# A change to a kernel

A Trainium2 kernel in raw Bass. Each change is traced through the code before it is run; then its result is given, and at the end why.

## The inputs

From the reference program:

~~~python
D_MODEL = 1024
BATCH = 1
SEQ = 1024
DEPTH = 1
CTX_LEN = 256
GRID_W = 64
CHUNK = 128
RET_HEADS = 4
RET_QK_DIM = 128
RET_V_DIM = 128
RET_WIDTH = RET_HEADS * RET_V_DIM
GMLP_GROUPS = 4
GMLP_GROUP_DIM = 128
GMLP_WIDTH = GMLP_GROUPS * GMLP_GROUP_DIM
MIX_WIDTH = RET_WIDTH + GMLP_WIDTH
IN_COLS = 4 * RET_WIDTH + 2 * GMLP_WIDTH
D_FF = 2816
N_MOD = 9
ROPE_BASE = 10000.0
EPS = 1e-6
kernel_name = "hybrid_retention_gmlp_macaron_dit"
_drawn_inputs = setup_inputs
def setup_inputs(seed: int = 0) -> dict:
    key = jax.random.key(seed)
    ks = jax.random.split(key, 20)
    f32 = jnp.float32
    nrm = lambda k, s, sc: jax.random.normal(k, s, f32) * sc
    base_rate = np.log(-np.log(1.0 - 2.0 ** (-5.0 - np.arange(RET_HEADS)))).astype(np.float32)
    ret_decay = jnp.asarray(base_rate)[None, None, :] + nrm(ks[12], (DEPTH, 2, RET_HEADS), 0.05)
    return {
        "x": nrm(ks[0], (BATCH, SEQ, D_MODEL), 1.0),
        "c": nrm(ks[1], (BATCH, D_MODEL), 1.0),
        "ctx": nrm(ks[2], (BATCH, CTX_LEN, D_MODEL), 1.0),
        "c_ctx": nrm(ks[3], (D_MODEL,), 1.0),
        "w_ada": nrm(ks[4], (DEPTH, D_MODEL, N_MOD * D_MODEL), 0.02),
        "b_ada": nrm(ks[5], (DEPTH, N_MOD * D_MODEL), 0.02),
        "norm_g": 1.0 + nrm(ks[6], (DEPTH, 3, D_MODEL), 0.02),
        "ffn1_w1": nrm(ks[7], (DEPTH, D_MODEL, 2 * D_FF), D_MODEL ** -0.5),
        "ffn1_w2": nrm(ks[8], (DEPTH, D_FF, D_MODEL), D_FF ** -0.5),
        "w_in": nrm(ks[9], (DEPTH, D_MODEL, IN_COLS), D_MODEL ** -0.5),
        "ret_decay": ret_decay,
        "gmlp_ws": nrm(ks[10], (DEPTH, GMLP_GROUPS, CHUNK, CHUNK), 0.5 * CHUNK ** -0.5),
        "gmlp_bs": 1.0 + nrm(ks[11], (DEPTH, GMLP_GROUPS, CHUNK), 0.02),
        "w_out": nrm(ks[13], (DEPTH, MIX_WIDTH, D_MODEL), MIX_WIDTH ** -0.5),
        "ffn2_w1": nrm(ks[14], (DEPTH, D_MODEL, 2 * D_FF), D_MODEL ** -0.5),
        "ffn2_w2": nrm(ks[15], (DEPTH, D_FF, D_MODEL), D_FF ** -0.5),
        "final_g": 1.0 + nrm(ks[16], (D_MODEL,), 0.02),
    }
def setup_inputs(seed=0):
    import zlib
    import numpy as np
    out = dict(_drawn_inputs(seed))
    spreads = {}
    factors = {}
    for name, (base, spread) in spreads.items():
        noise = np.random.default_rng([zlib.crc32(name.encode()), seed]).standard_normal(out[name].shape)
        drawn = base * np.exp(spread * noise) if base else spread * noise
        out[name] = __import__('jax').numpy.asarray(drawn.astype(out[name].dtype))
    for name, factor in factors.items():
        out[name] = (out[name] * factor).astype(out[name].dtype)
    return out
~~~

## The kernel

This version passes the check below. Parts that the changes do not touch are left out, as marked.

~~~python
from collections import namedtuple
from contextlib import ExitStack
import numpy as np
import concourse.bass as bass
from concourse import mybir
ALU = mybir.AluOpType
ACT = mybir.ActivationFunctionType
F32 = mybir.dt.float32
F32R = mybir.dt.float32r
P = 128
D = 1024
KT = D // P
# ... lines 13 to 18 left out
NMOD = 9
# ... lines 20 to 23 left out
UC = 256
N_ADA = NMOD * D // UC
# ... lines 26 to 30 left out
MIX_UNITS = ([("ctx", "ck", 0), ("ctx", "ck", 1), ("ctx", "cv", 0), ("ctx", "cv", 1)]
             + [("lat", a, p) for p in range(2) for a in ("k", "q", "v")]
             + [("lat", a, p) for a in ("g", "vg", "u") for p in range(2)]
             + [("out", tb, p) for tb in range(2) for p in range(4)])
# ... lines 35 to 38 left out
BLOCKS = [(1, 0, CTX), (0, 0, TB), (0, TB, TB)]
# ... lines 40 to 45 left out
ADA_CTX = 20
ADA_SUMS = (15, 14, 14, 14) + (11,) * 7 + (9, 12, 12, 12, 13)
NRING = 6
ADA_PERIODS = {14 + i: ADA_CTX + i for i in range(8)}
ADA_STEPS = tuple(range(ADA_CTX + 8, N_ADA))
NM = 7
A0, B_, A1, D_ = 0, 1, 7, 6
HALF = NF // 2
STEPS = NM * HALF
NSLOT = 6
MAJOR = 4
# ... lines 57 to 62 stand in the diff
ORDER1 = (0, 1, 6, 2, 3, 4, 5)
def mixer_fills():
    fills, late = [], []
    for i, (kind, a, p) in enumerate(MIX_UNITS):
        if kind == "ctx":
            fills.append((i, a, p, 0))
        elif kind == "out":
            fills += [(i, "out", a, 2 * p + t) for t in range(2)]
        elif a in ("v", "vg"):
            fills += [(i, a, p, j) for j in range(4)]
            if a == "v":
# ... lines 74 to 80 left out
        else:
            for n in range(4):
                t, tb = (n % 2, n // 2) if (a, p) in (("k", 0), ("u", 1)) else (n // 2, n % 2)
                fills.append((i, a, 2 * p + t, tb))
                if a == "u":
                    fills.append((i, "mixed", 2 * p + t, tb))
# ... lines 87 to 89 left out
FILLS = mixer_fills()
FILL = {(name, a, b): n for n, (_, name, a, b) in enumerate(FILLS)}
LAST_FILL = [max(n for n, f in enumerate(FILLS) if f[0] == i and f[1] in (a, kind)) for i, (kind, a, _) in enumerate(MIX_UNITS)]
# ... lines 93 to 97 left out
Block = namedtuple("Block", ("wraw wsum wh wl m p1 u2 u3 c11 c12 c22 g2 g1 fp fyd"))
# ... lines 99 to 106 left out
def layer(nc, x, ctx, c2, ada_units, w_units, w2_units, b_ada, norm_g, final_g, decay, ws, bs, cosine, sine, consts, powers, ident, out):
# ... lines 108 to 115 left out
    with stack:
# ... lines 117 to 130 left out
        WR = keep("WR", [P, 2, KT, UC], F32)
        WH = keep("WH", [P, 2, KT, UC], F32R)
        WL = keep("WL", [P, 2, KT, UC], F32R)
# ... lines 134 to 145 left out
        NEGH = keep("NEGH", [P, 32], F32)
# ... lines 147 to 219 left out
        SLOTS = []
# ... lines 221 to 227 left out
        PS = [stack.enter_context(nc.psum_tensor(f"PS{b}", [P, 512], F32)) for b in range(8)]
        ST_BANK, RB_BANK = PS[6], PS[7]
        sem = lambda name: stack.enter_context(nc.semaphore(name))
        s_c = sem("c_loaded")
        s_const = sem("const_loaded")
        s_cst = sem("decay_consts_loaded")
        s_rope = sem("rope_loaded")
        s_gw = sem("gmlp_weights_loaded")
        s_x = [sem(f"x_loaded{b}") for b in range(3)]
        s_first = [sem(f"ada_loaded{j}") for j in range(8)]
# ... lines 238 to 245 stand in the diff
        s_awh = sem("ada_high_done")
        s_awl = sem("ada_low_done")
        s_rows = sem("ada_rows_copied")
        s_asum = sem("ada_sum_chain")
        s_col = sem("ada_columns_ready")
        s_mods = sem("mods_done")
        s_coef = sem("coefficients_ready")
        s_lg = sem("log_decay_ready")
        s_sq = sem("squares_done")
        s_acc = sem("squares_added")
# ... lines 256 to 287 left out
        s_chain = sem("vector_chain")
        def block_semaphores(f):
            one = lambda name: sem(f"block{f}_{name}")
            some = lambda name, n: [one(f"{name}{i}") for i in range(n)]
            return Block(wraw=one("unit_loaded"), wsum=one("weight_sums_ready"),
# ... lines 293 to 296 left out
                         g1=one("silu_first_half_done"), fp=some("gated_ready", 2), fyd=one("down_added"))
        BS = [block_semaphores(f) for f in range(2)]
# ... lines 299 to 317 left out
        def release(n):
            _, name, a, b = FILLS[n]
# ... lines 320 to 331 left out
        def split_high(n):
            return (WH, WL)[ADA_SPLIT.index(n)][:, 0]
# ... lines 334 to 349 left out
        def tokens(t, b):
            _, t0, n = BLOCKS[b]
# ... lines 352 to 356 left out
        def weight_block(m, raw=None):
            raw = WR[:, 0] if raw is None else raw
# ... lines 359 to 380 left out
        def latent_places(a):
            if a in ADA_STEPS:
                i = a - ADA_STEPS[0]
# ... lines 384 to 412 left out
        def _(sp):
            sp.dma_start(CIN[:, :, :], c2).then_inc(s_c, 16)
            def unit(source, slot):
                sp.dma_start(WR[:, slot], source).then_inc(s_raw[slot], 16)
# ... lines 417 to 427 left out
            def tokens_in(b):
                _, t0, n = BLOCKS[b]
# ... lines 430 to 450 left out
            sp.wait_ge(s_lo[1], 1)
            unit(first_source(2), 1)
            for p in range(NF):
                b = p + 3
                if b < FIRST_UNITS:
                    sp.wait_ge(s_lo[(b + 1) % 2], (p + 1) // 2 + 1)
# ... lines 457 to 463 left out
            def feed_forward(f, at_step):
                (s_wraw, s_wl, s_m, s_fp) = (BS[f].wraw, BS[f].wl, BS[f].m, BS[f].fp)
                def block_unit(source):
                    sp.dma_start(WR[:, 0], source).then_inc(s_wraw, 16)
# ... lines 468 to 494 left out
                def latent_unit(a):
                    if a in ADA_STEPS[:2]:
                        sp.wait_ge(s_m[1], NF)
                    elif a in ADA_STEPS:
# ... lines 499 to 518 left out
                if f == 0:
                    sp.wait_ge(s_lo[0], FIRST_UNITS // 2)
# ... lines 521 to 524 left out
                else:
                    sp.wait_ge(s_cat, 16)
                    sp.dma_start(RAW1[:, :, :], source(1)).then_inc(s_raw1, 16)
                    sp.wait_ge(s_lo[0], unit_count(22))
# ... lines 529 to 552 left out
                for s in range(6, STEPS):
# ... lines 554 to 557 left out
                    if f == 0 and s % 8 == 6 and s // 8 < len(ADA_STEPS):
                        latent_unit(ADA_STEPS[s // 8])
            def mixer_loads(s):
                if s == 12:
                    sp.wait_ge(BS[0].m[4], NF)
                    sp.wait_ge(s_spill, 16)
                    sp.dma_start(XC[:, :, :], spill).then_inc(s_spill, 16)
                if s == 16:
                    sp.wait_ge(BS[0].wl, weights_done(0, NF - 1, 5))
                    unit(w_units[mix_unit(0)], 0)
                if s == 18:
                    sp.wait_ge(BS[0].fp[0], NF)
                    unit(w_units[mix_unit(1)], 1)
                if s == 60:
                    sp.wait_ge(s_lo[0], unit_count(0))
                    unit(w_units[mix_unit(2)], 0)
            feed_forward(0, mixer_loads)
            for i in range(2, len(MIX_UNITS)):
                if i > 2:
                    sp.wait_ge(s_lo[i % 2], unit_count(i - 2))
                    unit(w_units[mix_unit(i)], i % 2)
                if i == 2:
                    sp.wait_ge(BS[0].fyd, 4 * NM)
# ... lines 581 to 584 left out
                    sp.dma_start(SIN[:, :], sine).then_inc(s_rope, 16)
                if i == MIX_ADA:
                    sp.wait_ge(s_fill, FILL["yscale", HEADS - 1, 1] + 1)
                    sp.dma_start(WST[:, :, :], ws).then_inc(s_gw, 16)
                    sp.dma_start(BB[:, :, :], bs).then_inc(s_gw, 16)
            feed_forward(1, lambda s: None)
            stores = [(0, 0, 4), (0, 4, 8), (1, 0, 2), (1, 2, 4), (1, 4, 6), (1, 6, 7), (1, 7, 8)]
            for b, k, end in stores:
                sp.wait_ge(s_hf, 8 * J[3, b + 1] + end)
                sp.dma_start(out.rearrange("(k p) t -> p k t", p=P)[:, k:end, b * TB:(b + 1) * TB],
                             OUT[b][:, k:end, :]).then_inc(s_out, 16)
# ... lines 596 to 602 stand in the diff
                pool.wait_ge(s_hi, count)
                for k in range(0, KT, 2):
                    if step is not None:
                        pool.wait_ge(s_rl, step + k + 1)
                    ins = pool.tensor_tensor(WL[:, slot, k:k + 2], WR[:, slot, k:k + 2], WH[:, slot, k:k + 2].bitcast(F32),
                                             ALU.subtract)
                ins.then_inc(s_lo[slot], 1)
            def power(dst, src, ready, count, done):
                pool.wait_ge(ready, count)
                n = src.shape[-1]
                pool.tensor_tensor(dst, src, NEGH[:, 0:n], ALU.pow).then_inc(done, 1)
# ... lines 614 to 616 left out
            def norm_low(place, b, first=0, last=KT):
                _, hh, hl = streams(b)
                j = J[place, b]
                for k in range(first, last):
                    pool.wait_ge(s_hh, 8 * j + k + 1)
                    pool.tensor_tensor(tokens(hl, b)(k), modulated_tile(place, b, k), tokens(hh, b)(k).bitcast(F32),
                                       ALU.subtract).then_inc(s_hl, 1)
            def feed_forward(f):
                s_wh, s_wl, s_fp = BS[f].wh, BS[f].wl, BS[f].fp
                def low_part(slot, src, count):
                    pool.wait_ge(s_wh, count)
                    pool.tensor_tensor(WVL[:, slot], src, WVH[:, slot].bitcast(F32), ALU.subtract).then_inc(s_wl, 1)
                def weight_low(g, m, raw=None):
                    low_part(weight_slot(f, g, m), weight_block(m, raw), weights_done(f, g, m))
                def token_low(v, k):
                    high, low = token_block((3, 2, 4, 5)[v], k)
                    pool.wait_ge(s_vh[v], 4 * f + k + 1)
                    pool.tensor_tensor(low, token_sum(v)[:, k, :], high.bitcast(F32), ALU.subtract).then_inc(s_vl[v], 1)
                def gated_sums(g):
# ... lines 636 to 639 left out
                    if g >= HALF:
                        pool.wait_ge(s_trl, 16 * (HALF * f + g - HALF + 1))
                        pool.tensor_tensor(TBF[:, 0, :], first, TBF[:, 0, :], ALU.subtract).then_inc(s_ts, 1)
# ... lines 643 to 647 left out
                    if g < HALF:
                        pool.tensor_tensor(TBF[:, 2, :], first, second, ALU.subtract).then_inc(s_ts, 1)
                    else:
                        pool.tensor_tensor(TBF[:, 2, :], second, TBF[:, 1, :], ALU.subtract).then_inc(s_ts, 1)
                def weight_pair_sums(j):
# ... lines 653 to 655 left out
                    pool.tensor_tensor(s3, a11, a21, ALU.subtract).then_inc(s_w2s, 1)
# ... lines 657 to 659 left out
                    pool.tensor_tensor(a11, a21, a11, ALU.subtract).then_inc(s_w2s, 1)
                    pool.wait_ge(s_w2s, n + 3)
                    pool.tensor_tensor(a12, a12, a11, ALU.subtract).then_inc(s_w2s, 1)
                if f:
                    for n, slot in enumerate(DIRECT):
                        low_part(slot, direct_block(n), n + 1)
# ... lines 666 to 670 left out
                    for m in ORDER1[5:]:
                        weight_low(1, m, RAW1)
                else:
                    weight_low(1, 0)
                    pool.wait_ge(s_yb, NF)
                    for m in ORDER[1:]:
                        weight_low(1, m)
                for k in range(4):
                    token_low(3, k)
                for g in range(NF):
# ... lines 681 to 687 stand in the diff
            norm_rsqrt(0, 2)
            feed_forward(0)
            norm_rsqrt(1, 0)
            pool.wait_ge(s_w2st, 16 * HALF)
            pool.wait_ge(s_col, ADA_STEPS[0])
            pool.wait_ge(s_tst, sums_stored(0, NF - 1))
            low(0, 37)
            for k in range(KT):
                pool.wait_ge(s_hh, 8 * J[1, 0] + k + 1)
                pool.tensor_tensor(HCL[:, k, :], XC[:, k, :], HCH[:, k, :].bitcast(F32), ALU.subtract).then_inc(s_hl, 1)
# ... lines 698 to 716 left out
            def cat_low(n):
# ... lines 718 to 720 left out
                pool.tensor_tensor(HL[:, k, t0:t0 + TB], src, HH[:, k, t0:t0 + TB].bitcast(F32),
                                   ALU.subtract).then_inc(s_catl[0], 1)
# ... lines 723 to 747 left out
            feed_forward(1)
# ... lines 749 to 762 left out
        def _(act):
            def high(slot, raw_count):
                act.wait_ge(s_raw[slot], raw_count)
                act.activation(WH[:, slot], WR[:, slot], ACT.Copy).then_inc(s_hi, 1)
# ... lines 767 to 777 left out
            def norm_high(place, b, first=0, last=KT):
                _, hh, _ = streams(b)
# ... lines 780 to 835 left out
            def feed_forward(f, at_step):
                (s_wraw, s_wsum, s_wh, s_wl, s_m, s_p1, s_u2, s_u3, s_c11, s_c12, s_c22, s_g2, s_g1, s_fp, s_fyd) = BS[f]
                def high_part(slot, src):
                    act.activation(WVH[:, slot], src, ACT.Copy).then_inc(s_wh, 1)
# ... lines 840 to 873 left out
                def ring_high(s):
                    r = s % NSLOT
                    raw, _, high_part = SLOTS[r]
# ... lines 877 to 958 left out
            def last_added(f, n):
                act.wait_ge(BS[f].fyd, n)
            def mixer_opening(s):
                if s == 16:
                    act.wait_ge(s_spill, 32)
                    act.wait_ge(BS[0].m[5], NF)
                    for k in range(KT):
                        square(1, 0, k)
                if s == 20:
                    act.wait_ge(BS[0].c12, NF - 1)
                    act.wait_ge(BS[0].fp[1], NF)
# ... lines 970 to 994 left out
                if s == 74:
                    for k in range(4):
                        square(1, 2, k)
            feed_forward(0, mixer_opening)
            for k in range(KT):
                if k % 2 == 0:
                    last_added(0, 24 + k // 2 + 1)
                    square(1, 2, 4 + k // 2)
                token_modulated(1, 1, k)
                norm_high(1, 1, k, k + 1)
# ... lines 1005 to 1011 stand in the diff
            mix_high(5)
            def early_high(slot, src):
                act.activation(WVH[:, slot], src, ACT.Copy).then_inc(BS[1].wh, 1)
            def second_high(m):
                if m > 1:
                    act.wait_ge(BS[1].wsum, 4)
                early_high(weight_slot(1, 1, m), weight_block(m, RAW1))
            act.wait_ge(s_cst, 16)
            for dh in range(8):
                c0 = C_XIF if dh < 4 else C_XIB
# ... lines 1022 to 1029 left out
            for n, (i, name, a, b) in enumerate(FILLS):
# ... lines 1031 to 1074 left out
                if (name, a, b) == ("out", 1, 4):
                    act.wait_ge(BS[1].wraw, 16)
                    for n, slot in enumerate(DIRECT):
                        early_high(slot, direct_block(n))
# ... lines 1079 to 1092 left out
                        final_square(4 + k, 0, 4 + k, 16 + k + 1)
                    if s == 70:
                        final_square(8 + k, 0, k, 20 + k + 1)
            feed_forward(1, final_squares)
            for k in range(4):
                final_square(12 + k, 1, 4 + k, 24 + k + 1)
        @block.vector
        def _(dve):
            chain = [0]
            def link(ins):
                chain[0] += 1
# ... lines 1104 to 1109 stand in the diff
                ring = sq.shape[1]
                dve.wait_ge(s_sq, 8 * j + k + 1)
                if k == 0:
                    if j:
                        dve.wait_ge(s_st, j)
                    ins = dve.tensor_copy(acc[:, 0:n], sq[:, 0, 0:n])
                else:
                    dve.wait_ge(s_acc, 8 * j + k)
                    ins = dve.tensor_tensor(acc[:, 0:n], acc[:, 0:n], sq[:, k % ring, 0:n], ALU.add)
                ins.then_inc(s_acc, 1)
# ... lines 1120 to 1142 left out
            def split_low(n):
                dve.wait_ge(s_awh, ADA_SPLIT.index(n) + 1)
                dve.tensor_tensor(AWL[n][:, :, :], AW[n][:, :, :], split_high(n).bitcast(F32), ALU.subtract).then_inc(s_awl, 1)
            def ada_mods(n):
                a, ps = ADA_ORDER[n], PS[ADA_PE.index(n) % 4] if n in ADA_PE else None
                src = PS[6][:, 16 + 4 * (n % 4):20 + 4 * (n % 4)] if ps is None else ps[:, UC:UC + 4]
                dve.wait_ge(s_col, n + 1)
                dve.tensor_tensor(MODS[:, bass.ts(a, 2), :], src.rearrange("p (t s) -> p t s", t=2), BA[:, bass.ts(a, 2), :],
                                  ALU.add).then_inc(s_mods, 1)
            def ctx_mods(a):
                c = 16 + 4 * (a % 4)
                dve.tensor_tensor(MODS[:, bass.ts(a, 2), :], PS[6][:, c:c + 4].rearrange("p (t s) -> p t s", t=2),
                                  BA[:, bass.ts(a, 2), :], ALU.add).then_inc(s_mods, 1)
            def latent_mods(a):
                c, (_, _, bank) = 16 + 2 * (a % 8), latent_places(a)
                dve.wait_ge(s_col, a + 1)
                dve.tensor_tensor(MODS[:, bass.ts(a, 2), 0], bank[:, c:c + 2], BA[:, bass.ts(a, 2), 0],
                                  ALU.add).then_inc(s_mods, 1)
                if a == 23:
                    gate(1)
                if a == 31:
                    gain(2)
                if a == N_ADA - 1:
                    gate(2)
            def gain(place):
                n = 1 if place == 2 else 2
                dve.wait_ge(s_mods, 4 * (3 * place + 2))
# ... lines 1170 to 1173 left out
            def gate(place):
                n = 1 if place else 2
                dve.wait_ge(s_mods, 4 * (3 * place + 3))
# ... lines 1177 to 1179 left out
            def first_gain(i):
                dve.wait_ge(s_mods, 2 * i + 2)
# ... lines 1182 to 1185 left out
            def ada_sum(n):
                j, k, v = n // 16, n % 16 // 2, n % 2
                a = ADA_DVE[j] if j < len(ADA_DVE) else 8 + j - len(ADA_DVE)
                if n % 16 == 0:
                    dve.wait_ge(s_first[a % 8], load_count(a))
                    if j >= 3:
                        e = j - 3
                        dve.wait_ge(s_col, 1 + (ADA_DVE[e] if e < len(ADA_DVE) else 8 + e - len(ADA_DVE)))
# ... lines 1194 to 1200 left out
            def latent_sums(a, half):
                sums, links = sums_count(a - 1), 15 * sums_count(ADA_CTX - 1) + 6 * (a - ADA_CTX)
                unit, acc, _ = latent_places(a)
                if half == 0:
                    dve.wait_ge(s_first[a % 2], latent_load_count(a))
                    if a in ADA_STEPS:
                        dve.wait_ge(BS[0].m[1], NF)
                    elif a > ADA_CTX + 1:
                        dve.wait_ge(s_col, a - 1)
# ... lines 1210 to 1221 left out
            def block_low(b):
                slot = (b + 1) % 2
                dve.wait_ge(s_hi, b + 1)
                dve.tensor_tensor(WL[:, slot], WR[:, slot], WH[:, slot].bitcast(F32), ALU.subtract).then_inc(s_lo[slot], 1)
            dve.wait_ge(s_cs, 2)
            dve.tensor_tensor(CSS[:, :, 2:4], CS[:, :, :], CSS[:, :, 0:2].bitcast(F32), ALU.subtract).then_inc(s_cs, 1)
# ... lines 1228 to 1243 left out
            ada_rows(5)
            dve.wait_ge(s_rb, J[0, 0] + 1)
            for k in range(4):
                scaled(0, 0, k)
            ada_mods(3)
            first_gain(1)
            split_low(7)
            for k in range(4, KT):
                scaled(0, 0, k)
            ada_rows(6)
# ... lines 1254 to 1264 stand in the diff
                    dve.wait_ge(s_hh, 8 * j + k + 1)
                    dve.tensor_tensor(tokens(HL, b)(k), modulated_tile(0, b, k), tokens(HH, b)(k).bitcast(F32),
                                      ALU.subtract).then_inc(s_hl, 1)
            def token_sums(v, reads):
                dst, a, b = ((B11, B12, B11), (B22, B22, B11), (B12, B22, B12), (B21, B21, B22))[v]
                for k in range(4):
                    reads(k)
                    dve.tensor_tensor(dst[:, k, :], a[:, k, :], b[:, k, :], ALU.subtract).then_inc(s_v[v], 1)
            for p in range(NF):
                block_low(p + 1)
                if p and ada_units_done(p - 2) > ada_units_done(p - 3):
                    dve.wait_ge(s_col, ada_units_done(p - 2))
# ... lines 1277 to 1318 left out
            def feed_forward(f, at_step):
                (s_wraw, s_wsum, s_wh, s_wl, s_m, s_p1, s_u2, s_u3, s_c11, s_c12, s_c22, s_g2, s_g1, s_fp, s_fyd) = BS[f]
                def weight_sums(g, between=lambda n: None):
                    a11, a12, a22 = weight_block(0), weight_block(1), weight_block(5)
                    s1, s2, s3, s4 = weight_block(3), ST[:, 1], ST[:, 0], ST[:, 2]
                    dve.tensor_tensor(s3, a11, s1, ALU.subtract).then_inc(s_wsum, 1)
# ... lines 1325 to 1329 left out
                    dve.tensor_tensor(s2, s1, a11, ALU.subtract).then_inc(s_wsum, 1)
                    dve.wait_ge(s_wsum, 4 * g - 1)
                    dve.tensor_tensor(s4, a12, s2, ALU.subtract).then_inc(s_wsum, 1)
                def weight_low(g, m):
                    dve.wait_ge(s_wh, weights_done(f, g, m))
                    dve.tensor_tensor(WVL[:, m], weight_block(m), WVH[:, m].bitcast(F32), ALU.subtract).then_inc(s_wl, 1)
# ... lines 1336 to 1371 left out
                def ring_low(s):
                    raw, low_part, high_part = SLOTS[s % NSLOT]
                    dve.wait_ge(s_rh, STEPS * f + s + 1)
                    dve.tensor_tensor(low_part, raw, high_part.bitcast(F32), ALU.subtract).then_inc(s_rl, 1)
                def block_period(g, q):
# ... lines 1377 to 1391 left out
                    if a is not None:
                        latent_mods(a)
# ... lines 1394 to 1397 left out
                def token_low(v, k):
                    high, low = token_block((3, 2, 4, 5)[v], k)
                    dve.wait_ge(s_vh[v], 4 * f + k + 1)
                    dve.tensor_tensor(low, token_sum(v)[:, k, :], high.bitcast(F32), ALU.subtract).then_inc(s_vl[v], 1)
                if f:
# ... lines 1403 to 1407 left out
                    for k in range(4):
                        dve.wait_ge(s_hf, 8 * j + k + 1)
                        dve.tensor_tensor(B11[:, k, :], B12[:, k, :], B11[:, k, :], ALU.subtract).then_inc(s_v[0], 1)
# ... lines 1411 to 1413 left out
                    for k in range(4):
                        high, low = token_block(6, k)
                        dve.wait_ge(s_hh, 8 * j + 4 + k + 1)
                        dve.tensor_tensor(low, B22[:, k, :], high.bitcast(F32), ALU.subtract).then_inc(s_bl, 1)
                    for k in range(4):
                        dve.wait_ge(s_hl, 8 * j + k + 1)
                        dve.wait_ge(s_v[0], 4 * f + k + 1)
                        dve.tensor_tensor(B12[:, k, :], B22[:, k, :], B12[:, k, :], ALU.subtract).then_inc(s_v[2], 1)
                    for k in range(4):
                        dve.wait_ge(s_v[2], 4 * f + k + 1)
                        dve.wait_ge(s_bl, k + 1)
                        dve.tensor_tensor(B22[:, k, :], B22[:, k, :], B11[:, k, :], ALU.subtract).then_inc(s_v[1], 1)
                    dve.wait_ge(s_wl, weights_done(f, 1, ORDER1[2]))
                    for m in (2, 3):
                        dve.wait_ge(s_wh, weights_done(f, 1, m))
                        dve.tensor_tensor(WVL[:, SLOT1[m]], weight_block(m, RAW1), WVH[:, SLOT1[m]].bitcast(F32),
                                          ALU.subtract).then_inc(s_wl, 1)
                    for k in range(4):
                        dve.wait_ge(s_v[1], 4 * f + k + 1)
                        dve.tensor_tensor(B21[:, k, :], B21[:, k, :], B22[:, k, :], ALU.subtract).then_inc(s_v[3], 1)
# ... lines 1434 to 1441 left out
                else:
# ... lines 1443 to 1448 left out
                    dve.wait_ge(s_lo[1], FIRST_UNITS // 2 + 1)
# ... lines 1450 to 1477 left out
            def down_added(f, i, first=0, last=4):
                half, t = EVICT[i]
                for d in range(first, last):
                    dve.wait_ge(s_step, product_end(f, i) - (3 - d if i == NM - 1 else 0))
                    xv = X[:, 4 * half + d, t * TB:(t + 1) * TB]
                    dve.scalar_tensor_tensor(xv, PS[down_banks(i)[d]][:, :], GATE[:, 2 * f, 4 * half + d, 0:1], xv,
                                             ALU.mult, ALU.add).then_inc(BS[f].fyd, 1)
            def mixer_opening(s):
                if s % HALF == 3 and s > HALF:
                    down_added(0, s // HALF - 1)
                if s >= 10 and (s - 10) // 8 < len(ADA_STEPS) and s % 8 in (2, 5):
                    latent_sums(ADA_STEPS[(s - 10) // 8], s % 8 == 5)
                if s == 22:
# ... lines 1491 to 1496 stand in the diff
                        dve.tensor_tensor(XC[:, k, :], XC[:, k, :], scale_bank(1, 0)[:, 0:CTX], ALU.mult).then_inc(s_xm, 1)
                if s == 66:
                    for k in range(4):
                        add_square(1, 1, k)
                if s == 72:
                    for k in range(4, KT):
# ... lines 1503 to 1509 stand in the diff
                dve.tensor_tensor(WL[:, i % 2], WR[:, i % 2], WH[:, i % 2].bitcast(F32),
                                  ALU.subtract).then_inc(s_lo[i % 2], 1)
            def context_keys(a):
                n = FILL["ck", a, 0]
                dve.wait_ge(s_fill, n + 1)
                for tb in range(2):
                    for hh in range(2):
                        for d in range(2):
                            h = 2 * a + hh
                            z = Z_CTX[d][tb]
                            ins = dve.tensor_scalar(KC[:, d, tb, h, :], PS[n][:, tb * UC + hh * P:tb * UC + hh * P + P],
                                                    Z[:, 4 * d + h, z:z + 1], K_SCALE, ALU.mult, ALU.mult)
                ins.then_inc(s_free[n], 1)
            norm_mean(1, 1)
            for k in range(2):
                add_square(1, 2, k)
            down_added(0, 6, 0, 1)
            for k in range(2, 4):
                add_square(1, 2, k)
            dve.wait_ge(s_hl, 8 * (J[1, 0] + 1))
            dve.wait_ge(s_rb, J[1, 1] + 1)
            for d in range(4):
                if d:
                    down_added(0, 6, d, d + 1)
                    add_square(1, 2, 3 + d)
# ... lines 1535 to 1550 stand in the diff
                    link(dve.tensor_tensor(DM[:, h, :], DT[:, 0, :], CST[:, C_LOW:C_LOW + P], ALU.mult))
                    link(dve.tensor_tensor(DT[:, 0, :], DT[:, 1, :], CST[:, C_UP:C_UP + P], ALU.mult))
                    dve.tensor_tensor(DM[:, h, :], DM[:, h, :], DT[:, 0, :], ALU.add).then_inc(s_dec, 1)
            def read(*key):
                dve.wait_ge(*release(FILL[key]))
            def cat_low(b):
                cols = slice(b * TB, (b + 1) * TB)
                for k in range(1, KT, 2):
                    dve.wait_ge(s_cath, 8 * b + k + 1)
                    src = RET[:, k, cols] if k < 4 else GM[:, k - 4, cols]
                    dve.tensor_tensor(HL[:, k, cols], src, HH[:, k, cols].bitcast(F32),
                                      ALU.subtract).then_inc(s_catl[1], 1)
            def kind(i):
                return MIX_UNITS[i][0]
            def second_sums():
                sums = BS[1].wsum
                a11, a12, a22 = weight_block(0, RAW1), weight_block(1, RAW1), weight_block(5, RAW1)
                s1, s2, s3, s4 = weight_block(3, RAW1), ST[:, 1], ST[:, 0], ST[:, 2]
                dve.tensor_tensor(s3, a11, s1, ALU.subtract).then_inc(sums, 1)
# ... lines 1570 to 1572 left out
                dve.tensor_tensor(s2, s1, a11, ALU.subtract).then_inc(sums, 1)
                dve.wait_ge(sums, 3)
                dve.tensor_tensor(s4, a12, s2, ALU.subtract).then_inc(sums, 1)
            n_rope = n_gate = 0
            for n, (i, name, a, b) in enumerate(FILLS):
# ... lines 1578 to 1628 left out
                elif name == "vg":
# ... lines 1630 to 1634 left out
                    link(ins)
                    for c, g in tiles:
                        ins = dve.bn_aggr(MV[:, 2 * c + g, :], BST[:, 2 * c + g, :])
                    link(ins)
                    if b == 3:
                        dve.tensor_scalar(MS[:, 16:32], MV[:, :, 1], EPS, None, ALU.add).then_inc(s_lv, 1)
                        dve.wait_ge(s_lr, a + 1)
                        for c in range(NCH):
                            for g in range(2):
                                m = 2 * c + g
                                tile = v[:, c, g * P:(g + 1) * P]
                                ins = dve.tensor_scalar(tile, tile, MV[:, m, 0:1], RS[:, 16 + m:17 + m],
                                                        ALU.subtract, ALU.mult)
# ... lines 1648 to 1659 left out
                elif name == "out":
# ... lines 1661 to 1673 left out
                    if n + 1 == FIRST_FILL[DVE_UNIT - 1]:
                        unit_low(DVE_UNIT)
                        dve.wait_ge(s_lo[1], unit_count(DVE_UNIT))
# ... lines 1677 to 1683 left out
            feed_forward(1, final_downs)
# ... lines 1685 to 1695 left out
        def _(pe):
# ... lines 1697 to 1700 left out
            def norm_sum(place, b):
                j, n, acc = J[place, b], BLOCKS[b][2], NB[place, b][1]
                pe.wait_ge(s_acc, 8 * (j + 1))
                if j:
                    pe.wait_ge(s_ms, j)
                for c in range(n // P):
                    ins = pe.matmul(ST_BANK[:, c:c + 1], acc[:, c * P:(c + 1) * P], ONES[:, 0:1], start=True, stop=True)
                ins.then_inc(s_st, 1)
            def norm_scale(place, b):
                j, n = J[place, b], BLOCKS[b][2]
                bank = scale_bank(place, b)
                pe.wait_ge(s_rs, j + 1)
                earlier = [i for i, key in enumerate(NORMS[:j]) if scale_bank(*key) is bank]
                if earlier:
                    pe.wait_ge(s_hf if place else s_xm, 8 * (earlier[-1] + 1))
                for c in range(n // P):
                    ins = pe.transpose(bank[:, c * P:(c + 1) * P], RS[:, c:c + 1].to_broadcast([P, P]), ID[:, :])
                ins.then_inc(s_rb, 1)
            def first_columns(n):
# ... lines 1720 to 1725 left out
                ins.then_inc(s_col, 1)
            def ctx_columns(n, j):
# ... lines 1728 to 1732 left out
                ins.then_inc(s_col, 1)
            def latent_columns(a):
                _, acc, bank = latent_places(a)
                pe.wait_ge(s_adv, sums_count(a))
                for t in range(2):
                    c = 16 + 2 * (a % 8) + t
                    ins = pe.matmul(bank[:, c:c + 1], acc[:, t * P:(t + 1) * P], ONES[:, 0:1], start=True, stop=True)
                ins.then_inc(s_col, 1)
            def first_product(n):
                r = ADA_PE.index(n)
                pe.wait_ge(s_first[n], 16)
                if r >= 4:
                    pe.wait_ge(s_mods, ADA_PE[r - 4] + 1)
# ... lines 1746 to 1748 left out
            def split_product(n):
                r, i = ADA_PE.index(n), ADA_SPLIT.index(n)
                pe.wait_ge(s_awh, i + 1)
                pe.wait_ge(s_mods, ADA_PE[r - 4] + 1)
# ... lines 1753 to 1766 left out
            norm_sum(0, 0)
# ... lines 1768 to 1770 left out
            first_product(5)
            norm_scale(0, 0)
            pe.wait_ge(s_ms, J[0, 0] + 1)
            ctx_columns(3, 0)
            first_columns(4)
            pe.wait_ge(s_cs, 4)
            split_product(6)
            first_columns(5)
            split_product(7)
            first_columns(6)
            first_columns(7)
# ... lines 1782 to 1788 stand in the diff
                    cols = slice(half * P, (half + 1) * P)
# ... lines 1790 to 1795 stand in the diff
            def ctx_down(p):
                pe.wait_ge(s_prod, p + 1)
                pe.wait_ge(s_w2raw[p % 2], 16 * (p // 2 + 1))
                for d in range(KT):
                    dst = PS[2 + d // 2][:, d % 2 * CTX:(d % 2 + 1) * CTX]
                    ins = pe.matmul(dst, W2RB[:, p % 2, d * P:(d + 1) * P], PR[:, p % 2, :],
                                    start=p == 0 and d % 2 == 0, stop=p == NF - 1, skip_group_check=True)
                ins.then_inc(s_yb, 1)
            for p in range(NF):
                if p == 1:
                    pe.wait_ge(s_mods, 8)
# ... lines 1807 to 1809 left out
                if p in (8, 12):
                    pe.wait_ge(s_mods, ada_units_done(p - 2))
                    norm_sum(0, p // 4 - 1)
                if ada_units_done(p - 1) > ada_units_done(p - 2):
                    pe.wait_ge(s_mods, ada_units_done(p - 2))
# ... lines 1815 to 1817 left out
                if p in (10, 15):
                    norm_scale(0, 1 + p // 15)
# ... lines 1820 to 1825 left out
            def feed_forward(f, at_step, at_tile):
                (s_wraw, s_wsum, s_wh, s_wl, s_m, s_p1, s_u2, s_u3, s_c11, s_c12, s_c22, s_g2, s_g1, s_fp, s_fyd) = BS[f]
                def product(g, q, m, ready=None):
                    bank, slot = product_bank(m, q), weight_slot(f, g, m)
                    pe.wait_ge(s_wl, weights_done(f, g, m))
                    for k in range(4):
# ... lines 1832 to 1835 left out
                        wh, wl = WVH[:, slot, k, :], WVL[:, slot, k, :]
# ... lines 1837 to 1840 left out
                def direct(bank, t, n, done=None, ready=None, base=0):
                    slot, half = DIRECT[n], n % 2
                    cols = slice(t * TB, (t + 1) * TB)
                    pe.wait_ge(s_wl, n + 1)
                    for k in range(4):
                        if ready is not None:
                            pe.wait_ge(ready, base + k + 1)
                        ins = mm3(PS[bank][:, :], WVH[:, slot, k, :], WVL[:, slot, k, :], HH[:, 4 * half + k, cols],
# ... lines 1849 to 1851 left out
                def block_period(g, q):
# ... lines 1853 to 1862 left out
                    if f == 0 and g in ADA_PERIODS:
                        latent_columns(ADA_PERIODS[g])
# ... lines 1865 to 1868 left out
                def step_tile(s, d):
                    i, j = divmod(s, HALF)
                    _, low_part, high_part = SLOTS[s % NSLOT]
# ... lines 1872 to 1884 left out
                def down_product():
                    if f:
                        pe.wait_ge(s_xm, 8 * (J[2, 2] + 1))
                    pe.wait_ge(s_fp[1], 1)
                    pe.wait_ge(s_mods, N_ADA if f else ADA_STEPS[0])
                    for s in range(STEPS - MAJOR):
                        if s == HALF:
                            pe.wait_ge(s_c11, NF - 1)
                            pe.wait_ge(s_c12, NF - 1)
                            pe.wait_ge(s_c22, NF - 1)
# ... lines 1895 to 1900 stand in the diff
                        for s in range(STEPS - MAJOR, STEPS):
                            if d == 0:
                                pe.wait_ge(s_rl, STEPS * f + s + 1)
                            ins = step_tile(s, d)
                        ins.then_inc(s_step, 1)
                        at_tile(d)
                def unit_direct(bank, t, gate, first, last, done=None):
                    w, cols = slice(0, P) if gate else slice(P, 2 * P), slice(t * TB, (t + 1) * TB)
                    for k in range(first, last):
                        ins = mm3(PS[bank][:, :], WH[:, 1, k, w], WL[:, 1, k, w], HH[:, k, cols], HL[:, k, cols],
# ... lines 1911 to 1913 left out
                if f:
                    pe.wait_ge(s_mods, N_ADA)
# ... lines 1916 to 1919 left out
                    norm_sum(2, 2)
                    direct(A0, 0, 1, s_m[1])
                    norm_scale(2, 2)
# ... lines 1923 to 1933 left out
                else:
                    pe.wait_ge(s_lo[1], FIRST_UNITS // 2 + 1)
# ... lines 1936 to 1958 left out
                pe.wait_ge(s_u3, 1)
                product(1, 1, 6)
                pe.wait_ge(s_c22, 1)
                product(1, 1, 5, s_vl[3])
                for g in range(2, NF):
                    block_period(g, g % 2)
                down_product()
            def mixer_opening(s):
                if s == 25:
                    pe.wait_ge(BS[0].fyd, 8)
# ... lines 1969 to 1980 stand in the diff
                wh, wl = WH[:, slot], WL[:, slot]
                if n == 1:
                    pe.wait_ge(s_mods, N_ADA)
                if n == FIRST_FILL[i]:
                    pe.wait_ge(s_lo[slot], unit_count(i))
                if n >= NRING:
                    pe.wait_ge(*release(n - NRING))
                elif n >= 2:
                    pe.wait_ge(BS[0].fyd, 4 * NM)
                cols = slice(b * TB, (b + 1) * TB)
                hh = a % 2
                if name in ("ck", "cv"):
                    pe.wait_ge(s_hl, 8 * (J[1, 0] + 1))
                    for tb in range(2):
                        for k in range(KT):
# ... lines 1996 to 2001 stand in the diff
                    for h in range(HEADS):
                        for tb in range(2):
                            ins = pe.matmul(ps[:, h * P:(h + 1) * P], KC[:, a, tb, h, :],
                                            VC[:, tb, h * P:(h + 1) * P], start=(tb == 0), stop=(tb == 1))
                elif name in ("v", "vg"):
                    for c in range(2):
                        for k in range(KT):
                            t = slice((2 * b + c) * P, (2 * b + c + 1) * P)
                            ins = mm3(ps[:, c * UC:(c + 1) * UC], HH[:, k, t], HL[:, k, t],
                                      wh[:, k, :], wl[:, k, :], k == 0, k == KT - 1)
# ... lines 2012 to 2065 left out
                    for c in range(NCH):
                        ins = pe.matmul(ps[:, c:c + 1], KF[:, hh, c * P:(c + 1) * P], ONES[:, 0:1], start=True, stop=True)
                elif name == "yscale":
                    pe.wait_ge(s_yr, a + 1)
                    for c in range(4):
                        ins = pe.transpose(ps[:, c * P:(c + 1) * P], RS[:, 8 + 4 * b + c:9 + 4 * b + c].to_broadcast([P, P]),
                                           ID[:, :])
                elif name == "out":
                    for k in range(KT):
                        pe.wait_ge(s_catl[k % 2], 4 * a + k // 2 + 1)
                        w = slice(b % 2 * P, (b % 2 + 1) * P)
# ... lines 2077 to 2084 stand in the diff
                    norm_sum(2, 1)
                if (name, a, b) == ("out", 1, 2):
                    norm_scale(2, 1)
            def final_sum(s):
                if s == STEPS - MAJOR - 1:
                    pe.wait_ge(BS[1].fyd, 24)
                    square_sum(0, 4, (s_qt[0], KT - 1), first=True).then_inc(s_st, 1)
            def final_norm(d):
                if d == 1:
                    norm_scale(3, 1)
                if d == 2:
# ... lines 2096 to 2102 left out
            feed_forward(1, final_sum, final_norm)
            norm_scale(3, 2)
# ... lines 2105 to 2130 left out
def kernel(x, c, ctx, c_ctx, w_ada, b_ada, norm_g, ffn1_w1, ffn1_w2, w_in, ret_decay,
# ... lines 2132 to 2141 left out
    for i, (kind, part, p) in enumerate(MIX_UNITS):
        if i == MIX_ADA:
            stream.append(ada[N_ADA - 2:])
# ... lines 2145 to 2169 left out
~~~

## The check

Each version is built for the chip and then run in the instruction-level simulator with its race detector on. The run must end, and the outputs must be finite and agree with the reference within bounds. A version can fail by a data race, a semaphore race, a deadlock, NaN or inf, wrong values, a read of memory that it has not written, or a refusal by the build. The simulator fills memory that was never written with NaN and refuses most reads of bytes that still belong to an earlier tile.

## Change 1, to the kernel above

~~~diff
--- before.py
+++ after.py
@@ -57,6 +57,7 @@
 SUMS = 4 * HALF
 ORDER = (0, 1, 2, 3, 4, 6, 5)
 Y_BANKS, Z_BANKS = (2, 3, 4, 5), (0, 1, 6, 7)
+COLUMN_STEPS = ((26, 8, ADA_STEPS[:2]), (70, 24, ADA_STEPS[2:5]))
 EVICT = ((0, 1), (0, 1), (0, 0), (1, 0), (1, 0), (0, 0), (1, 1))
 DIRECT = (2, 3, 4, 5)
 SLOT1 = (0, 1, 4, 2, 3, 5, 6)
@@ -238,8 +239,8 @@
         s_adv = sem("ada_sums_ready")
         s_raw = [sem(f"unit_loaded{s}") for s in range(2)]
         s_hi = sem("unit_high_done")
+        s_half = sem("first_unit_low_half_done")
         s_lo = [sem(f"unit_low_done{s}") for s in range(2)]
-        s_negh = sem("power_ready")
         s_w2raw = [sem(f"ctx_down_unit_loaded{s}") for s in range(2)]
         s_cs = sem("silu_c_ready")
         s_ada = sem("ada_product_ready")
@@ -596,7 +597,6 @@
             sp.wait_ge(s_out, 16 * len(stores))
         @block.gpsimd
         def _(pool):
-            pool.memset(NEGH[:, :], -0.5).then_inc(s_negh, 1)
             def low(i, step=None):
                 unit_low(i % 2, FIRST_UNITS + i + 1, step)
             def unit_low(slot, count, step):
@@ -681,7 +681,7 @@
                     gated_sums(g)
                     if 1 <= g <= HALF:
                         weight_pair_sums(g - 1)
-            pool.wait_ge(s_negh, 1)
+            pool.wait_ge(s_chain, 2)
             norm_rsqrt(0, 0)
             norm_low(0, 0)
             norm_rsqrt(0, 1)
@@ -1005,7 +1005,7 @@
             mix_high(2)
             mix_high(3)
             for k in range(KT):
-                if k == 4:
+                if k == 3:
                     mix_high(4)
                 token_modulated(1, 2, k)
                 norm_high(1, 2, k, k + 1)
@@ -1104,6 +1104,7 @@
                 ins.then_inc(s_chain, 1)
                 dve.wait_ge(s_chain, chain[0])
             link(dve.memset(ONES[:, :], 1.0))
+            link(dve.memset(NEGH[:, :], -0.5))
             def add_square(place, b, k):
                 n, j = BLOCKS[b][2], J[place, b]
                 sq, acc = NB[place, b]
@@ -1254,11 +1255,13 @@
             ada_mods(4)
             ada_mods(5)
             first_gain(2)
-            block_low(0)
             ada_rows(7)
+            dve.wait_ge(s_hi, 1)
+            dve.tensor_tensor(WL[:, 1, 0:4], WR[:, 1, 0:4], WH[:, 1, 0:4].bitcast(F32), ALU.subtract).then_inc(s_half, 1)
             ada_mods(6)
             ada_mods(7)
             first_gain(3)
+            dve.tensor_tensor(WL[:, 1, 4:KT], WR[:, 1, 4:KT], WH[:, 1, 4:KT].bitcast(F32), ALU.subtract).then_inc(s_lo[1], 1)
             def tokens_low(b, first, last):
                 j = J[0, b]
                 for k in range(first, last):
@@ -1491,6 +1494,11 @@
                     add_squares(1, 0)
                 if s == 29:
                     norm_mean(1, 0)
+                for at, _, units in COLUMN_STEPS[:1]:
+                    if s == at + 6:
+                        dve.wait_ge(s_col, units[-1] + 1)
+                        for a in units:
+                            latent_mods(a)
                 if s == 34:
                     dve.wait_ge(s_rb, J[1, 0] + 1)
                     for k in range(KT):
@@ -1503,7 +1511,7 @@
                         add_square(1, 1, k)
             feed_forward(0, mixer_opening)
             dve.wait_ge(s_col, N_ADA)
-            for a in ADA_STEPS:
+            for a in ADA_STEPS[2:]:
                 latent_mods(a)
             def unit_low(i):
                 dve.wait_ge(s_hi, FIRST_UNITS + i + 1)
@@ -1535,16 +1543,17 @@
                 for k in (2 * d, 2 * d + 1):
                     scaled(1, 1, k)
             add_square(1, 2, 7)
+            context_keys(0)
             norm_mean(1, 2)
-            context_keys(0)
             unit_low(2)
-            context_keys(1)
-            unit_low(3)
             dve.wait_ge(s_rb, J[1, 2] + 1)
             for k in range(KT):
+                if k == 4:
+                    unit_low(3)
+                if k == 6:
+                    unit_low(4)
+                    context_keys(1)
                 scaled(1, 2, k)
-                if k == 4:
-                    unit_low(4)
             def masks():
                 for h in range(HEADS):
                     dve.wait_ge(s_exp, 17 + 2 * h + 2)
@@ -1782,7 +1791,10 @@
             pe.wait_ge(s_mods, 6)
             def ctx_gate_up(p):
                 slot, bank = (p + 1) % 2, PS[p % 2]
-                pe.wait_ge(s_lo[slot], p // 2 + 1)
+                if p:
+                    pe.wait_ge(s_lo[slot], p // 2 + 1)
+                else:
+                    pe.wait_ge(s_half, 1)
                 if p >= 2:
                     pe.wait_ge(s_prod, p - 1)
                 for half in range(2):
@@ -1790,6 +1802,8 @@
                     for k in range(KT):
                         if p == half == 0:
                             pe.wait_ge(s_hl, k + 1)
+                            if k == 4:
+                                pe.wait_ge(s_lo[slot], 1)
                         ins = mm3(bank[:, half * CTX:(half + 1) * CTX], WH[:, slot, k, cols], WL[:, slot, k, cols],
                                   HCHB[:, k, :], HCLB[:, k, :], k == 0, k == KT - 1)
                 ins.then_inc(s_gu, 1)
@@ -1895,6 +1909,7 @@
                             pe.wait_ge(s_g1, NF)
                         if s == 3 * HALF and f == 0:
                             pe.wait_ge(s_xm, 8 * (J[1, 0] + 1))
+                            pe.wait_ge(s_mods, COLUMN_STEPS[1][2][0])
                         down_step(s)
                         at_step(s)
                     for d in range(4):
@@ -1969,12 +1984,20 @@
                     norm_sum(1, 0)
                 if s == 30:
                     norm_scale(1, 0)
+                for at, evicted, units in COLUMN_STEPS:
+                    if s == at:
+                        pe.wait_ge(BS[0].fyd, evicted)
+                        for a in units:
+                            latent_columns(a)
                 if s == STEPS - MAJOR - 1:
-                    pe.wait_ge(BS[0].fyd, 24)
                     norm_sum(1, 1)
-                    for a in ADA_STEPS:
+            def mixer_tile(d):
+                if d == 0:
+                    for a in ADA_STEPS[5:]:
                         latent_columns(a)
-            feed_forward(0, mixer_opening, lambda d: norm_scale(1, 1) if d == 1 else None)
+                if d == 1:
+                    norm_scale(1, 1)
+            feed_forward(0, mixer_opening, mixer_tile)
             for n, (i, name, a, b) in enumerate(FILLS):
                 ps = PS[n % NRING]
                 slot = i % 2
@@ -1996,6 +2019,8 @@
                             t = slice(tb * P, (tb + 1) * P)
                             ins = mm3(ps[:, tb * UC:(tb + 1) * UC], HCH[:, k, t], HCL[:, k, t],
                                       wh[:, k, :], wl[:, k, :], k == 0, k == KT - 1)
+                        if n == 1 and tb == 0:
+                            norm_sum(1, 2)
                 elif name == "state0":
                     for key in (("ck", 0, 0), ("ck", 1, 0), ("cv", 0, 0), ("cv", 1, 0)):
                         pe.wait_ge(*release(FILL[key]))
@@ -2077,8 +2102,6 @@
                         ins = mm3(ps[:, :], wh[:, k, w], wl[:, k, w], HH[:, k, a * TB:(a + 1) * TB],
                                   HL[:, k, a * TB:(a + 1) * TB], k == 0, k == KT - 1)
                 ins.then_inc(s_fill, 1)
-                if n == 0:
-                    norm_sum(1, 2)
                 if n == 1:
                     norm_scale(1, 2)
                 if (name, a, b) == ("out", 1, 1):
~~~

### Trace

1. Hunks in order.
   - Adds `COLUMN_STEPS`.
   - Replaces `s_negh` by `s_half`, so the semaphore total is unchanged.
   - Moves the NEGH memset from pool to DVE, and pool waits `s_chain >= 2`.
   - ACT issues `mix_high(4)` at k==3 instead of 4.
   - Splits `block_low(0)` into two DVE halves (WL slot 1, `s_half` then `s_lo[1]`).
   - DVE evicts latent units 28 and 29 at s==32; the tail evicts from 30 on.
   - DVE reorders `context_keys`, `norm_mean(1, 2)`, `unit_low(3)` and `unit_low(4)`.
   - PE `ctx_gate_up(0)` waits `s_half`, then `s_lo[1]` at k==4.
   - PE waits `s_mods >= 30` at s==33.
   - PE latent columns go to s==26, s==70 and tile 0.
   - `norm_sum(1, 2)` moves inside fill 1.

2. NEGH: who writes it before pool reads it? `link(dve.memset(ONES...))` takes `s_chain` to 1 and `link(dve.memset(NEGH...))` takes it to 2. Each link waits for its own value before going on, so value 2 cannot be met by another increment. Pool's `wait_ge(s_chain, 2)` stands before `norm_rsqrt(0, 0)`. Later links count from `chain[0]`, so they shift by one consistently. The memset is fp32 in SBUF, legal on DVE. Closed.

3. Split low of unit 0: slot (0+1)%2 = 1. DVE waits `s_hi >= 1`, then writes WL[:,1,0:4] and increments `s_half`. After mods 6 and 7 and `first_gain(3)`, it writes WL[:,1,4:8] and raises `s_lo[1]` to 1. PE at p=0, half=0 reads k 0..3 after `s_half`. At k=4 the condition `p == half == 0` holds and it waits `s_lo[1] >= 1`; half=1 comes later on the same queue. For p=1, slot 0, the wait is `s_lo[0] >= 1`; for p=2, slot 1, it is `s_lo[1] >= 2`, as before.
   SP reloads WR slot 1 after `s_lo[1] >= 1`. The first half has read its rows by then, because the Trainium skill's PSUM page states that the VectorE queue is strict FIFO and the first half is issued earlier.

4. Could delaying `s_lo[1]` lock the start? It now needs `ada_mods(7)`, hence `s_col >= 8`. PE issues `first_columns(7)` before `ctx_gate_up(0)`, and `ada_rows(7)` is ahead of the split. The ada unit 7 load must already have arrived, since `split_low(7)` and `ada_rows(6)` precede the old `block_low(0)` as well. No cycle is visible.

5. Latent columns, first group. `ADA_STEPS` is 28..35, HALF is 11, STEPS is 77. At s=26 PE needs sums of 28 and 29. DVE runs `latent_sums` for 28 at s=10 and 13, and for 29 at s=18 and 21. `fyd >= 8` comes from `down_added` at DVE s=14 and s=25, which need products 0 and 1, finished by PE s=21. DVE at s=32 waits `s_col >= 30`, given by PE at s=26. It evicts 28 and 29, bringing `s_mods` from 28 to 30. PE at s=33 waits exactly `COLUMN_STEPS[1][2][0]` = 30. DVE step 32 needs nothing from PE step 33, so no deadlock is seen.

6. Which bank do these columns use, and can it collide with neighbours? At s=25 PE writes PS[6] in `norm_sum(1, 0)`, and DVE reads PS[6] in `norm_mean(1, 0)` at s=29 ordered only after that sum. A latent write to PS[6] at PE s=26 would be unordered with that read. `norm_scale(1, 0)` at s=30 raises the same question for its bank against the DVE read at s=32. The body of `latent_places` is left out.
   Printed evidence: fill 0 takes PS[0] with no `s_mods` wait, whereas fill 1, taking PS[1], has `if n == 1: pe.wait_ge(s_mods, N_ADA)`. That wait fits a late DVE eviction from PS[1]. The old `fyd >= 24` before the columns fits a Z bank, and (0, 1, 6, 7) contains 1. With PS[1], the stats reads of PS[6] are in another bank. The printed lines point to no collision, though the bank itself is not printed.

7. PS[1] over time: product 1 uses the Z banks and is evicted at `fyd >= 8`; product 2 (s 22..32) uses the Y banks. The columns land at s=26 and are read at DVE s=32. Product 3 starts at s=33 behind `s_mods >= 30`. Product 5 ends at s=65, and its eviction at DVE s=69 gives `fyd` 24. PE at s=70 waits 24 and writes 30, 31 and 32, whose sums ended by DVE s=45. `norm_sum(1, 1)` at s=72 lost its own `fyd` wait, but s=70 on the same queue holds it.

8. Tile 0 writes 33, 34 and 35; the sums of 35 finish at DVE s=69. DVE waits `s_col >= 36` before any tail `latent_mods`, so no PE column write overlaps those reads. `norm_scale(1, 1)` at d==1 needs `norm_mean(1, 1)`, which needs `s_col` 36 from d==0, already issued. Tail order 30..35: at 31, `gain(2)` waits `s_mods >= 32`, met by 30 plus two; at 35, `gate(2)` waits 36. Closed.

9. `norm_sum(1, 2)` in fill 1 after tb=0: it waits for eight additions. DVE reaches `add_square(1, 2, 7)` before `context_keys(0)` and before anything depending on fill 1. Its output bank PS[6] is outside the ring PS[0..5], and the last product used Y banks. The accumulation group open in PS[1] is in a different bank, so the zero region of the sum leaves it alone. `context_keys(0)` needs fill 0, which has already been issued.

10. Tail reorder: `unit_low(3)` at k=4 needs `mix_high(3)`, issued by ACT ahead of its loop. `unit_low(4)` at k=6 needs `mix_high(4)`, issued at ACT k=3 after tokens 0..2, whose `scaled` results DVE has finished. The load of unit 4 needs `s_lo[0]` of unit 2, done earlier by `unit_low(2)`. Fill 2 needs only unit 2 and `fyd` 28. `context_keys(1)` after this needs fill 1. Fill 7 and `state0` wait on its release, but nothing in k=0..6 depends on them. The slot-free wait inside `mix_high` is left out; its code is unchanged and fill 2 can finish.

11. Weighing: counts for `s_mods`, `s_col`, `s_lo` and `s_chain` all agree, and no cycle was found. The riskiest new access is the latent column write at s=26 next to the stats reads. It is closed by the fill 1 wait on `N_ADA`, which indicates PS[1], and by the new `s_mods` wait at s=33. The forecast is a pass, with the unprinted bank as the remaining doubt.

Verdict before the run: it passes the check (chance of passing: 80 in 100).

### Result

The version passed the check. It also gave the right result on a Trainium2 chip.

## Why change 1 passed

A near version failed with a data race:

~~~text
PsumBankConflict: PSUM bank conflict (core 0): DVE READ(PS1) and the earlier PE WRITE(PS1) both use PSUM bank 1, partitions 0-31, and nothing orders them: the earlier instruction is PE instruction #3596 and engine DVE is only synchronized with PE instructions through #3594.
Prior Instruction I-13396 :  PE Matmult out=[dt.float32@PS1_set+27:[[512, 128], [1, 1]]] in=[dt.float32@ONES_61_set:[[128, 128], [1, 1]], dt.float32@HHF_162_set+1152:[[8192, 128], [1, 128]]] start_tensor_calc=True stop_tensor_calc=True tile_size=(128, 128) tile_position=(0, 0)  update:S[ada_columns_ready]++1
[cut]
~~~

From that version to this one:

~~~diff
--- before.py
+++ after.py
@@ -58,5 +58,5 @@
 ORDER = (0, 1, 2, 3, 4, 6, 5)
 Y_BANKS, Z_BANKS = (2, 3, 4, 5), (0, 1, 6, 7)
-COLUMN_STEPS = ((26, 8, ADA_STEPS[:2]), (48, 16, ADA_STEPS[2:5]), (70, 24, ADA_STEPS[5:]))
+COLUMN_STEPS = ((26, 8, ADA_STEPS[:2]), (70, 24, ADA_STEPS[2:5]))
 EVICT = ((0, 1), (0, 1), (0, 0), (1, 0), (1, 0), (0, 0), (1, 1))
 DIRECT = (2, 3, 4, 5)
@@ -1495,6 +1495,7 @@
                 if s == 29:
                     norm_mean(1, 0)
-                for at, _, units in COLUMN_STEPS[:2]:
+                for at, _, units in COLUMN_STEPS[:1]:
                     if s == at + 6:
+                        dve.wait_ge(s_col, units[-1] + 1)
                         for a in units:
                             latent_mods(a)
@@ -1510,5 +1511,6 @@
                         add_square(1, 1, k)
             feed_forward(0, mixer_opening)
-            for a in COLUMN_STEPS[2][2]:
+            dve.wait_ge(s_col, N_ADA)
+            for a in ADA_STEPS[2:]:
                 latent_mods(a)
             def unit_low(i):
@@ -1909,6 +1911,4 @@
                             pe.wait_ge(s_xm, 8 * (J[1, 0] + 1))
                             pe.wait_ge(s_mods, COLUMN_STEPS[1][2][0])
-                        if s == 5 * HALF and f == 0:
-                            pe.wait_ge(s_mods, COLUMN_STEPS[2][2][0])
                         down_step(s)
                         at_step(s)
@@ -1992,5 +1992,11 @@
                 if s == STEPS - MAJOR - 1:
                     norm_sum(1, 1)
-            feed_forward(0, mixer_opening, lambda d: norm_scale(1, 1) if d == 1 else None)
+            def mixer_tile(d):
+                if d == 0:
+                    for a in ADA_STEPS[5:]:
+                        latent_columns(a)
+                if d == 1:
+                    norm_scale(1, 1)
+            feed_forward(0, mixer_opening, mixer_tile)
             for n, (i, name, a, b) in enumerate(FILLS):
                 ps = PS[n % NRING]
~~~

The easiest place to break is the reading back of latent columns. Unit `a` sits in columns 16 + 2·(a % 8) and the next one, so units 28 and 29 take 24 to 27. `latent_mods(a)` waits only `s_col >= a + 1`. With that wait alone, DVE reads unit 28 at `s_col` 29 while PE may still write unit 29. The Trainium skill's PSUM page gives the rule: two engines at once on one bank and quadrant collide, even at disjoint columns.

The near version did this. Its message names PE's write at `PS1_set+27`, second column of unit 29, instruction #3596, with DVE synchronized only through #3594. The read is likely unit 28's: #3594 would be that unit's last matmul.

Here `dve.wait_ge(s_col, units[-1] + 1)` holds DVE until 30 before either read, and `dve.wait_ge(s_col, N_ADA)` holds the tail until 36, after the columns of tile 0. In the other direction, `pe.wait_ge(s_mods, COLUMN_STEPS[1][2][0])` holds PE's `s == 3 * HALF` step until both reads are done. `pe.wait_ge(BS[0].fyd, evicted)` puts the column writes behind the earlier evictions. The near version's chip result is not run.

The trace in hindsight. Step 8 decided the tail: `s_col` 36 before any read, "so no PE column write overlaps those reads". Step 5 found the wait for 30 but used it only for counts and deadlock. Step 11 credits the safety to "the fill 1 wait on `N_ADA`" and "the new `s_mods` wait at s=33"; neither keeps PE's unit 29 write off DVE's unit 28 read, and the `s_col` wait for 30 does.

Step 9, "The accumulation group open in PS[1]", is false: `norm_sum(1, 2)` follows the k loop, so the tb=0 group has ended. Step 10, "Fill 2 needs only unit 2 and `fyd` 28", is false: it also waits on `s_hl` and queues behind `norm_scale(1, 2)`.

Step 6 guessed PS[1] with `latent_places` left out; the message confirms it for unit 29.

To carry over. When several small PE results share one PSUM bank and are read back one by one, and nothing holds PE's next write behind the earlier read, check that the reader waits for the last write of the group, not only for the columns it reads.
